# A change to a kernel

A Trainium2 kernel in raw Bass. Each change is traced through the code before it is run; then its result is given, and at the end why.

## The inputs

From the reference program:

~~~python
D_MODEL = 1024
BATCH = 1
SEQ = 512
DEPTH = 1
CHUNK = 64
NORM_EPS = 1e-6
N_HEADS_A = 4
HEAD_DIM_A = 128
KEY_DIM_A = N_HEADS_A * HEAD_DIM_A
VAL_DIM_A = N_HEADS_A * HEAD_DIM_A
CONV_WIDTH = 4
CONV_DIM = 2 * KEY_DIM_A + VAL_DIM_A
N_Q_HEADS_B = 8
N_KV_HEADS_B = 2
GQA_GROUP = N_Q_HEADS_B // N_KV_HEADS_B
HEAD_DIM_B = 64
Q_DIM_B = N_Q_HEADS_B * HEAD_DIM_B
KV_DIM_B = N_KV_HEADS_B * HEAD_DIM_B
WINDOW = 128
WINDOW_CHUNKS = WINDOW // CHUNK
IN_PROJ_WIDTHS = (CONV_DIM, VAL_DIM_A, N_HEADS_A, N_HEADS_A, Q_DIM_B, KV_DIM_B, KV_DIM_B, D_MODEL, D_MODEL)
IN_PROJ_DIM = sum(IN_PROJ_WIDTHS)
N_EXPERT_GROUPS = 4
EXPERTS_PER_GROUP = 4
N_EXPERTS = N_EXPERT_GROUPS * EXPERTS_PER_GROUP
TOP_K_IN_GROUP = 2
D_FF_EXPERT = 256
kernel_name = "hybrid_deltanet_swa_hmoe_block"
_drawn_inputs = setup_inputs
def setup_inputs(seed: int = 0) -> dict:
    key = jax.random.key(seed)
    ks = jax.random.split(key, 20)
    f32 = jnp.float32
    L = DEPTH
    def dense(k, shape, fan_in):
        return jax.random.normal(k, shape, f32) * fan_in ** -0.5
    def gain(k, shape):
        return 1.0 + 0.02 * jax.random.normal(k, shape, f32)
    dt = jnp.exp(jax.random.uniform(ks[5], (L, N_HEADS_A), f32, jnp.log(1e-3), jnp.log(1e-1)))
    return {
        "x": jax.random.normal(ks[0], (BATCH, SEQ, D_MODEL), f32),
        "norm_mix_w": gain(ks[1], (L, D_MODEL)),
        "w_in": dense(ks[2], (L, D_MODEL, IN_PROJ_DIM), D_MODEL),
        "conv_w": dense(ks[3], (L, CONV_WIDTH, CONV_DIM), CONV_WIDTH),
        "a_log": jnp.log(jax.random.uniform(ks[4], (L, N_HEADS_A), f32, 1.0, 16.0)),
        "dt_bias": dt + jnp.log(-jnp.expm1(-dt)),
        "delta_norm_w": gain(ks[6], (L, HEAD_DIM_A)),
        "sinks": 0.5 * jax.random.normal(ks[7], (L, N_Q_HEADS_B), f32),
        "w_out_a": dense(ks[8], (L, VAL_DIM_A, D_MODEL), VAL_DIM_A),
        "w_out_b": dense(ks[9], (L, Q_DIM_B, D_MODEL), Q_DIM_B),
        "w_out": dense(ks[10], (L, D_MODEL, D_MODEL), D_MODEL),
        "norm_ffn_w": gain(ks[11], (L, D_MODEL)),
        "w_router_group": dense(ks[12], (L, D_MODEL, N_EXPERT_GROUPS), D_MODEL),
        "b_router_group": 0.01 * jax.random.normal(ks[13], (L, N_EXPERT_GROUPS), f32),
        "w_router_expert": dense(ks[14], (L, D_MODEL, N_EXPERTS), D_MODEL),
        "b_router_expert": 0.01 * jax.random.normal(ks[15], (L, N_EXPERTS), f32),
        "w_gate": dense(ks[16], (L, N_EXPERTS, D_MODEL, D_FF_EXPERT), D_MODEL),
        "w_up": dense(ks[17], (L, N_EXPERTS, D_MODEL, D_FF_EXPERT), D_MODEL),
        "w_down": dense(ks[18], (L, N_EXPERTS, D_FF_EXPERT, D_MODEL), D_FF_EXPERT),
        "norm_final_w": gain(ks[19], (D_MODEL,)),
    }
def setup_inputs(seed=0):
    import zlib
    import numpy as np
    out = dict(_drawn_inputs(seed))
    spreads = {}
    factors = {'norm_mix_w': 2.678,
     'delta_norm_w': 12.297,
     'sinks': 64.0,
     'b_router_group': 54.081,
     'b_router_expert': 38.696,
     'norm_final_w': 8.067,
     'norm_ffn_w': 8.0}
    for name, (base, spread) in spreads.items():
        noise = np.random.default_rng([zlib.crc32(name.encode()), seed]).standard_normal(out[name].shape)
        drawn = base * np.exp(spread * noise) if base else spread * noise
        out[name] = __import__('jax').numpy.asarray(drawn.astype(out[name].dtype))
    for name, factor in factors.items():
        out[name] = (out[name] * factor).astype(out[name].dtype)
    return out
~~~

## The kernel

This version passes the check below. Parts that the changes do not touch are left out, as marked.

~~~python
from contextlib import ExitStack
import numpy as np
import concourse.bass as bass
from concourse import mybir
F32 = mybir.dt.float32
F32R = mybir.dt.float32r
ALU = mybir.AluOpType
ACT = mybir.ActivationFunctionType
AX = mybir.AxisListType
P = 128
D = 1024
S = 512
KT = D // P
TT = S // P
# ... lines 15 to 21 left out
GRP = HB // KVB
# ... lines 23 to 45 left out
BLOCK = 32
HALF = BLOCK // 2
# ... lines 48 to 51 left out
UNITS = NE + OVER
SEQ = [0, 1, 2, 3]
for _i in range(5):
# ... lines 55 to 60 stand in the diff
EMPTY = 8192.0
def build(nc, a, out):
    ctx = ExitStack()
    cursor = [16512]
    def at(name, shape, dt, offset):
        return nc.alloc_sbuf_tensor_at(name, shape, dt, offset=offset)
# ... lines 67 to 70 left out
    def new(name, shape, dt=F32):
        return at(name, shape, dt, region(int(np.prod(shape[1:])) * 4))
    with ctx:
        def sem(name):
            return ctx.enter_context(nc.semaphore(name))
# ... lines 76 to 79 left out
        r_h = region(4 * 2 * KT * S)
# ... lines 81 to 84 left out
        r_main = region(4 * 2 * KT * S)
# ... lines 86 to 88 left out
        r_b = region(4 * (6 * S))
# ... lines 90 to 92 left out
        r_tmp = region(4 * 3584)
# ... lines 94 to 96 left out
        r_o = region(4 * TT * D + 64)
        ob_hi = at("oB_hi", [P, 4, S], F32R, r_o)
        ob_lo = at("oB_lo", [P, 4, S], F32R, r_o + 4 * 4 * S)
        y = at("y_T", [P, TT, D], F32, r_x)
        xpad = [at(f"conv_in{i}", [P, S + 8], F32, r_o + i * 4 * (S + 8)) for i in range(2)]
        cacc = [at(f"conv_acc{i}", [P, S], F32, r_o + 4160 + i * 4 * S) for i in range(2)]
        v_f = cacc[0]
        front = [at(f"row_sums{i}", [P, HA, P], F32, o) for i, o in enumerate((r_o + 8256, r_o + 10304, r_tmp, r_tmp + 2048))]
# ... lines 105 to 111 stand in the diff
        ba_hi, ba_lo = ba_hl[:, :, 0:8], ba_hl[:, :, 8:16]
        ba_t = at("ba_T", [P, TT, 8], F32, r_tmp + 5376)
        ba_f = at("ba_F", [16, S], F32, r_tmp + 6144)
        ga1 = at("decay_in", [P, TT, HA], F32, r_tmp + 5504)
        ga2 = at("decay_abs", [P, TT, HA], F32, r_tmp + 5568)
# ... lines 117 to 129 left out
        sub_t = at("sub_product", [P, BLOCK, HALF], F32, r_g + 22528)
# ... lines 131 to 139 left out
        ffn_raw = 16512
        eraw = [at(f"ew_raw{i}", [P, UH], F32, (r_g if i < 6 else r_b) + 4096 * (i % 6)) for i in range(EXPERT_RING)]
        gu_at = (r_main, ffn_raw)
# ... lines 143 to 153 left out
        ot = [at(f"unit_out{i}", [P, D], F32, r_h + 8192 + 4096 * i) for i in range(2)]
        xs_hi = [at(f"unit_in_hi{i}", [P, KT, P], F32R, r_h + 16384 + 8192 * i) for i in range(2)]
        xs_lo = [at(f"unit_in_lo{i}", [P, KT, P], F32R, r_h + 20480 + 8192 * i) for i in range(2)]
        eg = at("gate_silu", [P, FF], F32, r_b + 8192)
        ea = [at(f"hidden_T{i}", [P, FF], F32, r_b + 9216 + 1024 * i) for i in range(2)]
        ea_hi = at("hidden_hi", [P, 2, P], F32R, r_tmp + 12288)
# ... lines 160 to 167 stand in the diff
            o = rt_at[0]
            rt_at[0] += (int(np.prod(shape[1:])) * 4 + 31) // 32 * 32
            return at(name, shape, dt, o)
        lg = rt("router_logits", [P, TT, NG + NE])
        gmx, gsm, gp = rt("group_max", [P, TT]), rt("group_sum", [P, TT]), rt("group_prob", [P, TT])
        gex, gkey, goh = rt("group_exp", [P, TT, NG]), rt("group_key", [P, TT, NG]), rt("group_onehot", [P, TT, NG])
        kmx = rt("key_max", [P, TT])
# ... lines 175 to 181 stand in the diff
        qs = rt("rank_shifted", [P, TT * NE])
        qm = rt("rank_of_chosen", [P, NE, TT], BF16)
        cnt, ovn, ends, obase = (rt(n_, [P, NE]) for n_ in ("tokens_of_expert", "extra_units", "extra_ends", "extra_base"))
        over = rt("count_over", [P, NE, 3])
        eprev = rt("extra_prefix", [P, NE, NE])
# ... lines 187 to 195 left out
        ident = new("ident", [P, P])
# ... lines 197 to 206 left out
        ssq = new("sum_squares", [P, TT])
# ... lines 208 to 227 left out
        before = new("earlier_tokens", [P, P])
        before_b = at("earlier_tokens_b", [P, P], BF16, region(2 * P))
        ones_b = at("ones_b", [P, P], BF16, region(2 * P))
        row_i = new("index_row_i", [P, P], I32)
# ... lines 232 to 238 left out
        ovid = [at(f"extra_token_codes{k}", [P, TT, 4], BF16, region(TT * 4 * 2)) for k in range(2)]
        wix = new("extra_weight_rows", [P, OVER, 4], I32)
# ... lines 241 to 246 stand in the diff
        x_in = [sem(f"x_in{t}") for t in range(TT)]
        small_in = sem("small_in")
# ... lines 249 to 282 left out
        ssq2, t_scaled, tt_ps, hf_act, hf_dve = sem("ssq2"), sem("ffn_scaled"), sem("ffn_F_ps"), sem("ffn_F_even"), sem("ffn_F_odd")
# ... lines 284 to 287 left out
        hot_done, ids_ps, ids_done = sem("rank_onehot_done"), sem("row_codes_ps"), sem("row_index_done")
        xg_in = [sem(f"unit_tokens_in{i}") for i in range(2)]
        ot_out = [sem(f"unit_rows_out{i}") for i in range(2)]
# ... lines 291 to 293 left out
        xt_ps, xs_hi_done, xs_lo_done = sem("unit_in_ps"), sem("unit_in_hi_done"), sem("unit_in_lo_done")
        gu_ps, gsilu, hid_done, hidt_ps = sem("gate_up_ps"), sem("gate_silu_done"), sem("hidden_done"), sem("hidden_F_ps")
        hid_hi, hid_lo, dn_ps, ot_done = sem("hidden_hi_done"), sem("hidden_lo_done"), sem("down_ps"), sem("unit_out_done")
        pair_in = [sem(f"expert_rows_in{t}") for t in range(TT)]
        tok_added = sem("y_added")
# ... lines 299 to 311 stand in the diff
            if u < 6:
                c0 = P * CONV_ORDER[2 * u]
# ... lines 314 to 340 left out
        def bc_mid(ap, n):
            return ap.unsqueeze(1).broadcast_to([ap.shape[0], n, ap.shape[1]])
        def bc_last(ap, n):
            return ap.unsqueeze(2).broadcast_to([ap.shape[0], ap.shape[1], n])
# ... lines 345 to 350 left out
        EARLY = 5
# ... lines 352 to 362 left out
        def out_count(n_, kh, t=TT - 1):
# ... lines 364 to 390 left out
        def down_banks(u):
            return (2, 3) if u == UNITS - 1 else (5, 6)
        def raw_sem(u, slot):
            return eraw_in[slot] if SEQ[u] < NE else extra_in[slot // 2]
        def place(kind, u, half=1):
# ... lines 396 to 402 left out
            return n % EXPERT_RING, (16 if SEQ[u] < NE else 32) * LOADS[n], n + 1
        def halves(gu, kind):
# ... lines 405 to 410 stand in the diff
        weight_rows = [w.rearrange("e (r k) f -> (e r) (k f)", k=KT // 2) for w in (a["w_gate"][0], a["w_up"][0])]
        weight_rows.append(a["w_down"][0].rearrange("e r d -> (e r) d"))
        kv_ = lambda r: r[:, :].rearrange("p (k n) -> p k n", k=KT)
        low_hbm = nc.dram_tensor("chunk_low_hbm", (P // BLOCK * TT * HA, BLOCK * BLOCK), F32)
# ... lines 415 to 426 left out
        def _(sp):
            for t in range(TT):
                sp.dma_start(x[:, t, :], a["x"][0, t * P:(t + 1) * P, :]).then_inc(x_in[t], 16)
            for u in range(UNITS_PRE):
# ... lines 431 to 433 left out
                for dst, src in unit_sources(u):
                    if u == 0:
                        sp.dma_start(dst[:, 0:KT // 2, :], src[:, 0:KT // 2, :]).then_inc(first_in, 16)
                        dst, src = dst[:, KT // 2:, :], src[:, KT // 2:, :]
                    sp.dma_start(dst, src).then_inc(raw_in[u % RING], 16)
                if u == U_SIDE - 1:
                    sp.wait_ge(low_done, TT)
                    for b in range(P // BLOCK):
                        bs = slice(BLOCK * b, BLOCK * (b + 1))
                        sp.dma_start(low_hbm[TT * HA * b:TT * HA * (b + 1), :].rearrange("c (i j) -> i c j", i=BLOCK),
# ... lines 444 to 462 left out
                if u == 1:
# ... lines 464 to 470 left out
                    for t in range(TT):
                        sp.dma_start(inv_hbm[:, HA * t:HA * (t + 1), :],
                                     sub_t[:, :, :].rearrange("p i c -> p (i c)").rearrange("p (h c) -> p h c", h=HA)).then_inc(scratch_out, 16)
            sp.wait_ge(mul_done, 16)
            sp.dma_start(y[:, :, :], a["x"][0].rearrange("(t p) d -> p t d", p=P)).then_inc(x2_in, 16)
            sp.dma_start(nfin[:, :], a["norm_final_w"].rearrange("(o d) -> o d", o=1).to_broadcast([P, D])).then_inc(x2_in, 16)
            sp.dma_start(nffn[:, :], a["norm_ffn_w"].to_broadcast([P, D])).then_inc(x2_in, 16)
            def load(kind, u):
                if SEQ[u] >= NE:
                    return
                for half in range(2):
                    slot, _, count = place(kind, u, half)
# ... lines 483 to 490 left out
            for t in range(TT):
                if t < TT - 1:
                    sp.wait_ge(t_scaled, t + 1)
                else:
                    sp.wait_ge(choice_exp, ROW_SCALED)
                sp.dma_start(h_rows[t * P:(t + 1) * P, :], tx[t][:, :]).then_inc(rows_out, 16)
            for u in range(1, UNITS - 1):
                load(KIND_G, u + 1)
                load(KIND_D, u - 1)
# ... lines 500 to 511 stand in the diff
            sp.wait_ge(stored, 16 * TT)
        @block.gpsimd
        def _(pool):
            n = [0]
            def link(ins):
# ... lines 517 to 522 stand in the diff
            nc.gpsimd.memset(ones[:, :], 1.0)
            link(nc.gpsimd.memset(tri[:, :], 1.0))
# ... lines 525 to 528 left out
            nc.gpsimd.tensor_scalar(negm[:, :], tri[:, :], -1.0, -NEG, ALU.add, ALU.mult).then_inc(pool_set, 1)
# ... lines 530 to 552 left out
            nc.gpsimd.iota(row_i[:, :], pattern=[[1, P]], base=-255, channel_multiplier=0).then_inc(pool_set, 1)
            nc.gpsimd.memset(sub_t[:, :, :], 0.0).then_inc(pool_set, 1)
            link(nc.gpsimd.memset(sub_x[:, :, :], 0.0))
            for half in range(2):
                x_ = sub_x[64 * half:64 * half + 64, :, :]
                link(nc.gpsimd.affine_select(out=x_, in_=x_, compare_op=ALU.not_equal, fill=1.0, base=-HALF * half,
                                             pattern=[[1, BLOCK], [-1, HALF]], channel_multiplier=0))
            pool.wait_ge(scratch_out, 16 * (TT + P // BLOCK))
            pool.wait_ge(low_in, 32)
            for j in range(BLOCK - 1):
                w = [P, BLOCK - 1 - j, HALF]
                link(nc.gpsimd.tensor_tensor(sub_t[:, j + 1:, :], sub_l[:, j + 1:, j:j + 1].broadcast_to(w),
                                             sub_x[:, j:j + 1, :].broadcast_to(w), ALU.mult))
                ins = nc.gpsimd.tensor_tensor(sub_x[:, j + 1:, :], sub_x[:, j + 1:, :], sub_t[:, j + 1:, :], ALU.subtract)
# ... lines 567 to 570 left out
            def fetch(u):
                c = SEQ[u]
                pool.wait_ge(ids_done, 1 + batch_of(c))
                if u >= 2:
                    pool.wait_ge(xt_ps, u - 1)
                nc.gpsimd.indirect_dma_start(
                    out=xg[u % 2][:, :], out_offset=None, in_=h_rows[:, :],
                    in_offset=bass.IndirectOffsetOnAxis(ap=ridx[:, c, 1:2], axis=0),
                    bounds_check=S - 1, oob_is_err=False).then_inc(xg_in[u % 2], 16)
            def load_extra(kind, u):
# ... lines 581 to 583 left out
                pool.wait_ge(choice_step, EXPERTS_KNOWN)
                for half in range(2):
                    slot, _, count = place(kind, u, half)
                    pool.wait_ge(elo_done, count - EXPERT_RING)
                    c = 2 * (kind == KIND_D) + half
                    nc.gpsimd.indirect_dma_start(
                        out=eraw[slot][:, :], out_offset=None, in_=weight_rows[kind],
                        in_offset=bass.IndirectOffsetOnAxis(ap=wix[:, x_, c:c + 1], axis=0),
# ... lines 592 to 599 stand in the diff
                    bounds_check=2 * S - 1, oob_is_err=False).then_inc(ot_out[u % 2], 16)
            pool.wait_ge(rows_out, 16 * TT)
            for u in range(4):
                fetch(u)
            for u in range(UNITS):
                load_extra(KIND_G, u + 4)
# ... lines 606 to 613 stand in the diff
            def link(ins):
                n[0] += 1
                ins.then_inc(act_step, 1)
                act.wait_ge(act_step, n[0])
            def split_hi(u):
# ... lines 619 to 621 left out
                act.activation(whi[u % RING][:, :], raw[u % RING][:, :], ACT.Copy).then_inc(hi_done, 1)
# ... lines 623 to 628 left out
            for t in range(TT):
                act.wait_ge(x_in[t], 16)
                link(act.activation(junk[:, :], x[:, t, :], ACT.Square, accum_out=ssq[:, t:t + 1]))
                act.activation(rst[:, t:t + 1], ssq[:, t:t + 1], ACT.Sqrt, scale=1.0 / D, bias=epsb[:, :]).then_inc(ssq_done, 1)
            act.wait_ge(first_in, 16)
            act.activation(kv_(whi[0])[:, 0:KT // 2, 0:P], kv_(raw[0])[:, 0:KT // 2, 0:P], ACT.Copy).then_inc(first_hi, 1)
            act.wait_ge(cols_done, 1)
            for k in range(KT):
                if k == KT // 2:
                    act.wait_ge(raw_in[0], raw_value(0))
                    act.activation(kv_(whi[0])[:, KT // 2:, 0:P], kv_(raw[0])[:, KT // 2:, 0:P], ACT.Copy).then_inc(hi_done, 1)
                act.wait_ge(ht_ps, k + 1)
                act.activation(h_hi[:, k, :], ps[k][:, :], ACT.Copy, scale=cols[:, k:k + 1]).then_inc(ht_hi, 1)
            act.activation(kv_(whi[0])[:, :, P:], kv_(raw[0])[:, :, P:], ACT.Copy).then_inc(hi_done, 1)
            act.wait_ge(small_in, 96)
            act.activation(ba_hi[:, :, :], ba_raw[:, :, :], ACT.Copy).then_inc(ba_hi_done, 1)
# ... lines 645 to 648 left out
            def square_sums(q):
                for t in range(TT):
# ... lines 651 to 653 left out
                    for h in range(HA):
                        ins = act.activation(sq_kq[:, h, :], bank4(turn_bank(t, q))[:, h, :], ACT.Square,
                                             accum_out=(ssq_q if q else ssk)[:, t, h:h + 1])
                    ins.then_inc(kqs_done, 1)
            def decay_exps(t):
                act.wait_ge(dec_in, t + 1)
                act.activation(dec_l[t % 2][:, :, :], dec_l[t % 2][:, :, :], ACT.Exp, scale=-1.0).then_inc(dec_done, 1)
                act.activation(kq[:, t, :, :], kq[:, t, :, :], ACT.Exp).then_inc(dec_done, 1)
                act.activation(front[t][:, :, :], bank4(2 + t % 2), ACT.Exp).then_inc(dec_done, 1)
            for i in range(ITEMS):
                act.wait_ge(proj_ps, i + 1)
                if i < CONV_ITEMS:
# ... lines 666 to 668 left out
                    act.activation(xpad[i % 2][:, 3:3 + S], ps[i % 2][:, :], ACT.Copy).then_inc(proj_evac, 1)
                elif i < 16:
                    act.activation(qb[:, i - 12, :], ps[i % 2][:, :], ACT.Copy).then_inc(proj_evac, 1)
                elif i == 16:
                    act.activation(kb[:, :], ps[i % 2][:, :], ACT.Copy).then_inc(proj_evac, 1)
# ... lines 674 to 704 left out
            def probs_exp(a_):
                c0, b = CHUNK if a_ >= 2 else P, a_ % 2
                act.wait_ge(max_done, a_ + 1)
                for h in range(GRP):
                    act.activation(pb[b][:, h, c0:], pb[b][:, h, c0:], ACT.Exp, bias=nmx[b][:, h:h + 1],
                                   accum_out=sms[b][:, h:h + 1])
# ... lines 711 to 792 left out
            def split_expert(kind, u):
                if kind == KIND_D:
                    if u == UNITS - 1:
                        act.wait_ge(gu_ps, u)
                    elif u:
                        act.wait_ge(dn_ps, u)
                    dst = [down_home(u)[0][:, h, :] for h in range(2)]
                else:
                    if u >= 2:
                        act.wait_ge(gu_ps, u - 1)
                    dst = halves(gu_hi[u % 2], kind)
                for half in range(2):
                    slot, arrived, _ = place(kind, u, half)
                    act.wait_ge(raw_sem(u, slot), arrived)
                    act.activation(dst[half], eraw[slot][:, :], ACT.Copy).then_inc(ehi_done, 1)
            for t in range(TT):
# ... lines 809 to 812 left out
                act.wait_ge(tt_ps, t + 1)
                act.activation(hf[0][:, :, t * P:(t + 1) * P], bank4(4 + t % 3), ACT.Copy).then_inc(hf_act, 1)
            def last_features(half):
                for k in range(4):
                    ins = act.activation(last_f[:, 4 * half + k, :], hf[half][:, k, S - P:], ACT.Copy,
                                         scale=cols[:, 57 + 4 * half + k:58 + 4 * half + k])
# ... lines 819 to 822 left out
            for t in range(TT):
                act.wait_ge(y_done, 4 + t + 1)
                if t:
                    act.wait_ge(ssq2, t)
                act.activation(junk_m[:, :], y[:, t, :], ACT.Square, accum_out=ssq[:, t:t + 1]).then_inc(ssq2, 1)
                act.wait_ge(ssq2, t + 1)
                act.activation(rst[:, t:t + 1], ssq[:, t:t + 1], ACT.Sqrt, scale=1.0 / D, bias=epsb[:, :]).then_inc(rms_root, 1)
# ... lines 830 to 832 left out
            act.wait_ge(tt_ps, 2 * TT + 1)
            for h in range(2):
                ins = act.activation(tx[TT - 1][:, S * h:S * (h + 1)], ps[2 + h][:, :], ACT.Copy, scale=rst[:, TT - 1:TT])
            ins.then_inc(choice_exp, 1)
            act.wait_ge(choice_step, GD_IN)
            act.activation(gex[:, :, :], gex[:, :, :], ACT.Exp).then_inc(choice_exp, 1)
            act.wait_ge(choice_step, ED_IN)
            act.activation(dif[:, :], dif[:, :], ACT.Exp).then_inc(choice_exp, 1)
            split_expert(KIND_G, 1)
            split_expert(KIND_U, 1)
            def split_in_hi(u):
                act.wait_ge(xt_ps, u + 1)
                if u >= 2:
                    act.wait_ge(gu_ps, u - 1)
                for h in range(2):
                    act.activation(xs_hi[u % 2][:, 4 * h:4 * h + 4, :], bank4(turn_bank_of(u, h)), ACT.Copy).then_inc(xs_hi_done, 1)
            def unit_out(u):
# ... lines 850 to 858 stand in the diff
                    act.wait_ge(gu_ps, u)
                    if u >= 2:
# ... lines 861 to 863 left out
                    split_expert(KIND_G, u + 1)
                if 2 <= u < UNITS:
# ... lines 866 to 871 stand in the diff
                    act.wait_ge(hidt_ps, u)
                    act.activation(ea_hi[:, :, :], hid_bank(u - 1), ACT.Copy).then_inc(hid_hi, 1)
                if u == UNITS - 1:
# ... lines 875 to 888 stand in the diff
        def _(dve):
            n = [0]
            def link(ins):
                n[0] += 1
                ins.then_inc(dve_step, 1)
                dve.wait_ge(dve_step, n[0])
            def split_lo(u):
                s = u % RING
                dve.wait_ge(hi_done, split_count(u))
                dve.tensor_tensor(wlo[s][:, :], raw[s][:, :], whi[s][:, :].bitcast(F32), ALU.subtract).then_inc(lo_done, 1)
# ... lines 899 to 909 left out
            dve.tensor_tensor(kv_(wlo[0])[:, 0:KT // 2, 0:P], kv_(raw[0])[:, 0:KT // 2, 0:P],
                              kv_(whi[0])[:, 0:KT // 2, 0:P].bitcast(F32), ALU.subtract).then_inc(half_done, 1)
            dve.wait_ge(cols_done, 1)
            for k in range(KT):
                if k == KT // 2:
                    dve.wait_ge(hi_done, 1)
                    dve.tensor_tensor(kv_(wlo[0])[:, KT // 2:, 0:P], kv_(raw[0])[:, KT // 2:, 0:P],
                                      kv_(whi[0])[:, KT // 2:, 0:P].bitcast(F32), ALU.subtract).then_inc(lo_done, 1)
                dve.wait_ge(ht_hi, k + 1)
                dve.scalar_tensor_tensor(h_lo[:, k, :], ps[k][:, :], cols[:, k:k + 1],
                                         h_hi[:, k, :].bitcast(F32), ALU.mult, ALU.subtract).then_inc(ht_lo, 1)
            dve.wait_ge(hi_done, split_count(0))
            dve.tensor_tensor(kv_(wlo[0])[:, :, P:], kv_(raw[0])[:, :, P:], kv_(whi[0])[:, :, P:].bitcast(F32),
                              ALU.subtract).then_inc(lo_done, 1)
# ... lines 924 to 926 left out
            dve.tensor_tensor(ba_lo[:, :, :], ba_raw[:, :, :], ba_hi[:, :, :].bitcast(F32), ALU.subtract).then_inc(ba_lo_done, 1)
# ... lines 928 to 1042 left out
            def score_max(a_):
# ... lines 1044 to 1048 left out
                for b in range(2):
                    bank = ps[b][:, :].rearrange("p (h c) -> p h c", h=2)
                    hs = GRP * g + 2 * b
# ... lines 1052 to 1172 left out
            def split_expert_lo(kind, u):
                for half in range(2):
                    slot, _, count = place(kind, u, half)
# ... lines 1176 to 1242 left out
            dve.tensor_tensor(gex[:, :, :], gl, bc_last(gmx[:, :], NG), ALU.subtract).then_inc(choice_step, 1)
# ... lines 1244 to 1251 left out
            dve.tensor_tensor(dif[:, :], m2[:, :], m1[:, :], ALU.subtract).then_inc(choice_step, 1)
            one_hot(e2[:, :, :], ig[:, :, :], m2[:, :], ekey[:, :, :])
            link(dve.tensor_tensor(e12[:, :, :], e1[:, :, :], e2[:, :, :], ALU.add))
            dve.tensor_tensor(selb[:, :, :, :], over_experts(goh[:, :, :]), over_groups(e12[:, :, :]), ALU.mult).then_inc(choice_step, 1)
# ... lines 1256 to 1267 left out
            def one_hots(b):
# ... lines 1269 to 1276 left out
                dve.tensor_tensor(hot[b % 2][:, :, 0:w], row_rep[:, :, 0:w], bc_mid(col, P), ALU.is_equal).then_inc(hot_done, 1)
            def row_ids(b):
# ... lines 1279 to 1282 left out
                dve.tensor_tensor(ridx[:, u0:u0 + n_u, :], idf[:, 0:n_u, :], codes[:, :, 2:3].broadcast_to([P, n_u, 2]),
                                  ALU.add).then_inc(ids_done, 1)
                dve.wait_ge(ids_done, b + 1)
# ... lines 1286 to 1293 left out
            row_ids(3)
            dve.wait_ge(choice_exp, GD_OUT)
# ... lines 1296 to 1305 stand in the diff
                for h in range(2):
                    dve.wait_ge(xs_hi_done, 2 * u + h + 1)
                    ins = dve.tensor_tensor(xs_lo[u % 2][:, 4 * h:4 * h + 4, :], bank4(turn_bank_of(u, h)),
                                            xs_hi[u % 2][:, 4 * h:4 * h + 4, :].bitcast(F32), ALU.subtract)
                ins.then_inc(xs_lo_done, 1)
            def extra_units():
# ... lines 1312 to 1318 left out
                dve.scalar_tensor_tensor(wix[:, :, :], bc_last(pex[:, :], 4), 2.0 * P, bc_mid(wbase[:, :], OVER),
                                         ALU.mult, ALU.add).then_inc(choice_step, 1)
# ... lines 1321 to 1324 left out
                link(dve.scalar_tensor_tensor(fpos[:, :, :], r3, float(P), hpos[:, :, :], ALU.is_ge, ALU.mult))
                link(dve.tensor_tensor(dprod[:, :, :], sel12[:, :, :, :, :].rearrange("p k t g e -> p k (t g e)"),
                                       bc_mid(fpos[:, :, :].rearrange("p t e -> p (t e)"), 2), ALU.mult))
                link(dve.tensor_reduce(dpos[:, :], dprod[:, :, :].rearrange("p k (t e) -> p (k t) e", t=TT), AX.X, ALU.add))
# ... lines 1329 to 1334 stand in the diff
            for u in range(UNITS + 1):
                if u:
# ... lines 1337 to 1346 left out
                if u:
# ... lines 1348 to 1350 left out
                    dve.tensor_tensor(ea_lo[:, :, :], hid_bank(u - 1), ea_hi[:, :, :].bitcast(F32),
                                      ALU.subtract).then_inc(hid_lo, 1)
# ... lines 1353 to 1355 left out
                    split_expert_lo(KIND_U, u + 1)
                if 1 <= u <= 4:
# ... lines 1358 to 1383 stand in the diff
                pe.matmul(out_ap, lhs_hi, rhs_hi, start=first, stop=False)
                pe.matmul(out_ap, lhs_hi, rhs_lo, start=False, stop=False)
# ... lines 1386 to 1389 left out
            for t in range(2):
# ... lines 1391 to 1393 left out
                if t == 0:
                    pe.wait_ge(rows_in, 64)
                    pe.transpose(ps[7][:, 0:65], rows[:, :], ident[0:65, 0:65]).then_inc(rows_ps, 1)
# ... lines 1397 to 1431 left out
            for i in range(ITEMS):
# ... lines 1433 to 1437 left out
                else:
                    pe.wait_ge(half_done, FIRST_ROWS_LO)
# ... lines 1440 to 1756 left out
            def unit_in(u):
                pe.wait_ge(xg_in[u % 2], 16 * (u // 2 + 1))
                if u == 1:
                    pe.wait_ge(ids_done, 4)
# ... lines 1761 to 1765 left out
                ins.then_inc(xt_ps, 1)
            def gate_up(u, ks):
# ... lines 1768 to 1771 left out
                if ks[-1] == KT - 1:
                    ins.then_inc(gu_ps, 1)
# ... lines 1774 to 1778 left out
            def down(u):
# ... lines 1780 to 1786 left out
                for n_ in range(2):
                    ns = slice(S * n_, S * (n_ + 1))
                    for f in range(2):
                        ins = three(ps[down_banks(u)[n_]][:, :], ea_hi[:, f, :], ea_lo[:, f, :], w_hi[:, f, ns], w_lo[:, f, ns],
                                    f == 0, f == 1)
                ins.then_inc(dn_ps, 1)
            unit_in(0)
# ... lines 1794 to 1799 stand in the diff
                pe.wait_ge(xs_lo_done, u + 1)
                if u >= 2:
# ... lines 1802 to 1805 left out
                gate_up(u, range(KT // 2, KT))
                if u:
# ... lines 1808 to 1813 stand in the diff
def kernel(**inputs):
    import concourse.bacc as bacc
# ... lines 1816 to 1826 left out
~~~

## The check

Each version is built for the chip and then run in the instruction-level simulator with its race detector on. The run must end, and the outputs must be finite and agree with the reference within bounds. A version can fail by a data race, a semaphore race, a deadlock, NaN or inf, wrong values, a read of memory that it has not written, or a refusal by the build. The simulator fills memory that was never written with NaN and refuses most reads of bytes that still belong to an earlier tile. The race detector takes semaphore waits and drains, with what follows from them, as order. Queue order serves between TensorE's matmuls and transposes, except in the row-tile case below; on another engine it does not order a compute instruction's write after an earlier compute instruction's read, whatever the distance. It also counts as data races, when nothing orders them, two engines on one PSUM bank and 32-partition quadrant, reads included; two matmuls from different row tiles of one tiling mode into one bank and quadrant; and two Pool instructions in which different Q7 cores both read or both write the same 16 partitions, the cores being counted from each operand's start partition. A wait on an engine's compute instruction covers its earlier compute instructions. Most reads of SBUF or PSUM bytes last written under another tensor's name are refused, padding included.

## Change 1, to the kernel above

~~~diff
--- before.py
+++ after.py
@@ -55,6 +55,8 @@
     SEQ += [NE + _i, 4 + 2 * _i, 5 + 2 * _i]
 SEQ += [NE + 5, 14, NE + 6, 15]
 EXPERT_RING = 8
+LATE = (UNITS - 2, UNITS - 1)
+DIAG = TT - 1
 UH = U // 2
 BF16 = mybir.dt.bfloat16
 I32 = mybir.dt.int32
@@ -105,7 +107,6 @@
         dec_l = [at(f"decay_to_earlier{i}", [P, HA, P], F32, r_o + 12352 + 2048 * i) for i in range(2)]
         sq_kq = at("square_kq_T", [P, HA, P], F32, r_tmp + 12288)
         junk = at("square_junk", [P, D], F32, r_tmp)
-        junk_f = at("square_junk_final", [P, D], F32, r_main)
         rows = at("small_rows", [65, P], F32, r_tmp + 4096)
         ba_raw = at("ba_raw", [P, KT, 8], F32, r_tmp + 4608)
         ba_hl = at("ba_hi_lo", [P, KT, 16], F32R, r_tmp + 4864)
@@ -160,8 +161,16 @@
         ea_lo = at("hidden_lo", [P, 2, P], F32R, r_tmp + 13312)
         nfin = at("norm_final_b", [P, D], F32, r_tmp + 4096)
         nffn = at("norm_ffn_b", [P, D], F32, r_tmp + 8192)
-        pair = [at(f"expert_rows{k}", [P, TT, D], F32, r_main + 16384 * k) for k in range(2)]
-        out_t = at("out_T", [P, TT, D], F32, ffn_raw)
+        out_t = at("out_T", [P, TT, D], F32, r_main)
+        junk_f = at("square_junk_final", [P, D], F32, r_main + 16384)
+        l_hi = [at(f"late_out_hi{i}", [P, D], F32R, o) for i, o in enumerate((r_h + 12288, r_h + 8192))]
+        l_lo = [at(f"late_out_lo{i}", [P, D], F32R, o) for i, o in enumerate((r_h + 4096, r_h))]
+        l_oh = [at(f"late_onehot{i}", [P, TT, P], F32R, r_tmp + 2048 * i) for i in range(2)]
+        row_f = at("index_row_f", [P, P], F32, r_b + 11264)
+        free_gu = gu_at[UNITS % 2] + 8192
+        pair_at = ((r_tmp + 8192, r_o), (r_o + 4096, r_h + 24576), (free_gu, free_gu + 4096), (free_gu + 16384, free_gu + 20480))
+        pair = [[at(f"expert_rows{t}_{k}", [P, D], F32, o) for k, o in enumerate(ks)] for t, ks in enumerate(pair_at)]
+        diag = at("second_weight_diagonal", [P, DIAG, P], F32, r_o + 8192)
         hot = [at(f"rank_onehot{i}", [P, P, 16], BF16, r_o + 4096 * i) for i in range(2)]
         rt_at = [r_o + 8192]
         def rt(name, shape, dt=F32):
@@ -175,7 +184,7 @@
         eprod = rt("group_logits", [P, TT, NG, EG])
         ig, ekey = rt("in_group", [P, TT, EG]), rt("expert_key", [P, TT, EG])
         e1, e2, e12 = rt("first_onehot", [P, TT, EG]), rt("second_onehot", [P, TT, EG]), rt("both_onehot", [P, TT, EG])
-        m1, m2, dif, w1, w2 = (rt(n_, [P, TT]) for n_ in ("first_logit", "second_logit", "logit_gap", "first_weight", "second_weight"))
+        m1, m2, dif = (rt(n_, [P, TT]) for n_ in ("first_logit", "second_logit", "logit_gap"))
         sel = rt("chosen", [P, TT, NG, EG])
         selb = rt("chosen_b", [P, TT, NG, EG], BF16)
         sel12 = rt("chosen_by_choice", [P, 2, TT, NG, EG])
@@ -241,6 +250,9 @@
         wbase = new("weight_row_of_partition", [P, 4])
         ridx = new("row_index", [P, UNITS + 1, 2], I32)
         brg = new("router_bias", [P, NG + NE])
+        w12 = new("slot_weights", [P, 2, TT])
+        w12_f = new("slot_weights_F", [2 * TT, P])
+        l_row, l_col, l_w = new("late_rows", [P, 2]), new("late_rows_by_tile", [P, 2, TT]), new("late_weights", [P, 2])
         row_rep = at("index_row_repeated", [P, P, 16], BF16, tri_at)
         assert cursor[0] <= 229368, cursor[0]
         ps = [ctx.enter_context(nc.psum_tensor(f"bank{i}", [P, S], F32)) for i in range(8)]
@@ -299,13 +311,16 @@
         pool_set = sem("gpsimd_set")
         IDENT_SET, CONSTS, DIST_SET, ROUTE_CONSTS, ZERO_SET, SUB_DONE = range(1, 7)
         choice_step = sem("choice_step")
-        GD_IN, ED_IN, SEL_DONE, EXPERTS_KNOWN = range(1, 5)
+        GD_IN, ED_IN, SEL_DONE, WEIGHTS_SET, EXPERTS_KNOWN, LATE_SET = range(1, 7)
         choice_exp = sem("choice_exp")
-        ROW_SCALED, GD_OUT, ED_OUT = range(1, 4)
+        ROW_SCALED, GD_OUT, ED_OUT, WEIGHTS_COPIED = range(1, 5)
+        WEIGHTS_TURNED = 2 * TT + 2
         fin_done, stored = sem("final_done"), sem("stored")
+        wt_out, wt_in = sem("slot_weights_out"), sem("late_weights_in")
+        late_hi, late_lo = sem("late_out_hi_done"), sem("late_out_lo_done")
         first_in, first_hi = sem("w_first_rows_in"), sem("w_first_rows_hi")
         half_done = sem("dve_half_done")
-        FIRST_ROWS_LO, LAST_OUT = 1, 2
+        FIRST_ROWS_LO = 1
         w_in = a["w_in"][0].rearrange("(k p) n -> p k n", p=P)
         def unit_sources(u):
             r = raw[u % RING][:, :].rearrange("p (k n) -> p k n", k=KT)
@@ -405,6 +420,8 @@
             return [gu[:, kind, KT // 2 * h:KT // 2 * (h + 1), :].rearrange("p k f -> p (k f)") for h in range(2)]
         h_rows = nc.dram_tensor("ffn_rows", (S, D), F32)
         o_rows = nc.dram_tensor("expert_rows_hbm", (2 * S, D), F32)
+        wt_rows = nc.dram_tensor("slot_weights_hbm", (2 * S, 1), F32)
+        late_bank = ((7, 1), (0, 4), (5, 6), (2, 3))
         w_gate_v = a["w_gate"][0].rearrange("e (p k) f -> e p (k f)", p=P)
         w_up_v = a["w_up"][0].rearrange("e (p k) f -> e p (k f)", p=P)
         w_down_v = a["w_down"][0].rearrange("e (f p) d -> e p f d", p=P)
@@ -500,12 +517,12 @@
                 load(KIND_U, u + 1)
             load(KIND_D, UNITS - 2)
             load(KIND_D, UNITS - 1)
-            sp.wait_ge(ot_out[(UNITS - 2) % 2], 16 * ((UNITS - 2) // 2 + 1))
-            sp.wait_ge(ot_out[(UNITS - 1) % 2], 16 * ((UNITS - 1) // 2 + 1))
-            sp.wait_ge(gu_ps, UNITS)
+            for u in (LATE[0] - 2, LATE[0] - 1):
+                sp.wait_ge(ot_out[u % 2], 16 * (u // 2 + 1))
+            sp.wait_ge(gu_ps, UNITS - 1)
             for t in range(TT):
                 for k in range(2):
-                    sp.dma_start(pair[k][:, t, :], o_rows[S * k + t * P:S * k + (t + 1) * P, :]).then_inc(pair_in[t], 16)
+                    sp.dma_start(pair[t][k][:, :], o_rows[S * k + t * P:S * k + (t + 1) * P, :]).then_inc(pair_in[t], 16)
             for t in range(TT):
                 sp.wait_ge(fin_done, t + 1)
                 sp.dma_start(out[0, t * P:(t + 1) * P, :], out_t[:, t, :]).then_inc(stored, 16)
@@ -517,6 +534,7 @@
                 n[0] += 1
                 ins.then_inc(pool_step, 1)
                 pool.wait_ge(pool_step, n[0])
+            nc.gpsimd.memset(l_w[:, :], 0.0)
             link(nc.gpsimd.memset(ident[:, :], 0.0))
             nc.gpsimd.affine_select(out=ident[:, :], in_=ident[:, :], compare_op=ALU.not_equal, fill=1.0,
                                     base=0, pattern=[[-1, P]], channel_multiplier=1).then_inc(pool_set, 1)
@@ -592,8 +610,6 @@
                         bounds_check=2 * P * NE - 1, oob_is_err=False).then_inc(extra_in[slot // 2], 16)
             def spread(u):
                 pool.wait_ge(ot_done, u + 1)
-                if u == UNITS - 1:
-                    pool.wait_ge(half_done, LAST_OUT)
                 nc.gpsimd.indirect_dma_start(
                     out=o_rows[:, :], out_offset=bass.IndirectOffsetOnAxis(ap=ridx[:, SEQ[u], 0:1], axis=0),
                     in_=ot[u % 2][:, :], in_offset=None,
@@ -606,8 +622,17 @@
                 if u + 4 < UNITS:
                     fetch(u + 4)
                 load_extra(KIND_D, u + 2)
-                spread(u)
+                if u < LATE[0]:
+                    spread(u)
                 load_extra(KIND_U, u + 4)
+                if u == 13:
+                    pool.wait_ge(wt_out, 16)
+                    pool.wait_ge(ids_done, EARLY + 4)
+                    for i, v in enumerate(LATE):
+                        nc.gpsimd.indirect_dma_start(
+                            out=l_w[:, i:i + 1], out_offset=None, in_=wt_rows[:, :],
+                            in_offset=bass.IndirectOffsetOnAxis(ap=ridx[:, SEQ[v], 0:1], axis=0),
+                            bounds_check=2 * S - 1, oob_is_err=False).then_inc(wt_in, 16)
         @block.scalar
         def _(act):
             n = [0]
@@ -850,9 +875,17 @@
                 act.wait_ge(dn_ps, u + 1)
                 if u >= 2:
                     act.wait_ge(ot_out[u % 2], 16 * (u // 2))
-                for h in range(1 if u == UNITS - 1 else 2):
-                    ins = act.activation(ot[u % 2][:, S * h:S * (h + 1)], ps[down_banks(u)[h]][:, :], ACT.Copy)
+                for h in range(2):
+                    ins = act.activation(ot[u % 2][:, S * h:S * (h + 1)], ps[5 + h][:, :], ACT.Copy)
                 ins.then_inc(ot_done, 1)
+            def late_out_hi(i):
+                u = LATE[i]
+                act.wait_ge(dn_ps, u + 1)
+                act.wait_ge(wt_in, 32)
+                act.wait_ge(ot_out[u % 2], 16 * (u // 2))
+                for h in range(2):
+                    act.activation(l_hi[i][:, S * h:S * (h + 1)], ps[down_banks(u)[h]][:, :], ACT.Copy,
+                                   scale=l_w[:, i:i + 1]).then_inc(late_hi, 1)
             split_in_hi(0)
             for u in range(UNITS + 1):
                 if u:
@@ -866,6 +899,11 @@
                     unit_out(u - 2)
                 if u + 1 < UNITS:
                     split_in_hi(u + 1)
+                if u == 0:
+                    act.wait_ge(tt_ps, WEIGHTS_TURNED)
+                    act.activation(w12_f[:, :], ps[1][0:2 * TT, 0:P], ACT.Copy).then_inc(choice_exp, 1)
+                    act.wait_ge(choice_exp, WEIGHTS_COPIED)
+                    act.dma_start(wt_rows[:, :].rearrange("(r p) o -> r (p o)", p=P), w12_f[:, :]).then_inc(wt_out, 16)
                 if u:
                     if u < UNITS:
                         split_expert(KIND_D, u - 1)
@@ -875,14 +913,14 @@
                     split_expert(KIND_D, u)
                 if 0 < u < UNITS - 1:
                     split_expert(KIND_U, u + 1)
-            unit_out(UNITS - 2)
-            unit_out(UNITS - 1)
+            late_out_hi(0)
+            late_out_hi(1)
             act.activation(warm[:, :], epsb[:, :], ACT.Sqrt)
             for t in range(TT):
                 act.wait_ge(tok_added, t + 1)
                 if t:
                     act.wait_ge(ssq2, TT + t)
-                act.activation(junk[:, :], y[:, t, :], ACT.Square, accum_out=ssq[:, t:t + 1]).then_inc(ssq2, 1)
+                act.activation(junk_f[:, :], y[:, t, :], ACT.Square, accum_out=ssq[:, t:t + 1]).then_inc(ssq2, 1)
                 act.wait_ge(ssq2, TT + t + 1)
                 act.activation(rst[:, t:t + 1], ssq[:, t:t + 1], ACT.Sqrt, scale=1.0 / D, bias=epsb[:, :]).then_inc(rms_root, 1)
         @block.vector
@@ -1296,10 +1334,10 @@
             link(dve.tensor_reduce(gsm[:, :], gex[:, :, :], AX.X, ALU.add))
             link(dve.reciprocal(gp[:, :], gsm[:, :]))
             dve.wait_ge(choice_exp, ED_OUT)
-            link(dve.tensor_scalar(w1[:, :], dif[:, :], 1.0, None, ALU.add))
-            link(dve.reciprocal(w1[:, :], w1[:, :]))
-            link(dve.tensor_tensor(w1[:, :], w1[:, :], gp[:, :], ALU.mult))
-            link(dve.tensor_tensor(w2[:, :], w1[:, :], dif[:, :], ALU.mult))
+            link(dve.tensor_scalar(w12[:, 0, :], dif[:, :], 1.0, None, ALU.add))
+            link(dve.reciprocal(w12[:, 0, :], w12[:, 0, :]))
+            link(dve.tensor_tensor(w12[:, 0, :], w12[:, 0, :], gp[:, :], ALU.mult))
+            dve.tensor_tensor(w12[:, 1, :], w12[:, 0, :], dif[:, :], ALU.mult).then_inc(choice_step, 1)
             row_ids(4)
             split_expert_lo(KIND_G, 1)
             def split_in_lo(u):
@@ -1329,6 +1367,16 @@
                 link(dve.tensor_tensor(zf[:, :, :], bc_mid(dpos[:, :], OVER), bc_last(slot_c[:, :], 2 * TT), ALU.subtract))
                 link(dve.tensor_scalar(zq[:, 0:OVER, :], zf[:, :, :], -256.0, -56.0, ALU.max, ALU.min))
                 one_hots(EARLY)
+            def late_tokens():
+                dve.tensor_copy(row_f[:, :], row_i[:, :])
+                for i, u in enumerate(LATE):
+                    ins = dve.tensor_copy(l_row[:, i:i + 1], ridx[:, SEQ[u], 1:2])
+                link(ins)
+                for t in range(TT):
+                    ins = dve.tensor_scalar(l_col[:, :, t], l_row[:, :], -float(P * t + 255), None, ALU.add)
+                link(ins)
+            def late_onehot(i):
+                dve.tensor_tensor(l_oh[i][:, :, :], bc_mid(row_f[:, :], TT), bc_last(l_col[:, i, :], P), ALU.is_equal)
             split_in_lo(0)
             split_expert_lo(KIND_U, 1)
             dve.memset(zq[:, OVER:, :], 0.0)
@@ -1358,26 +1406,51 @@
                     row_ids(EARLY + u - 1)
                     if u < 4:
                         one_hots(EARLY + u)
-            def add_experts(t):
+                if u == 6:
+                    late_tokens()
+                if u in (7, 8):
+                    late_onehot(u - 7)
+                if u == 9:
+                    dve.wait_ge(choice_step, WEIGHTS_SET)
+                    for t in range(DIAG):
+                        ins = dve.tensor_scalar(diag[:, t, :], ident[:, :], w12[:, 1, t:t + 1], None, ALU.mult)
+                    ins.then_inc(choice_step, 1)
+            def late_out_lo(i):
+                dve.wait_ge(xt_ps, LATE[i] + 1)
+                for h in range(2):
+                    hs = slice(S * h, S * (h + 1))
+                    dve.wait_ge(late_hi, 2 * i + h + 1)
+                    dve.scalar_tensor_tensor(l_lo[i][:, hs], ps[down_banks(LATE[i])[h]][:, :], l_w[:, i:i + 1],
+                                             l_hi[i][:, hs].bitcast(F32), ALU.mult, ALU.subtract).then_inc(late_lo, 1)
+            def add_pair(t, k):
                 dve.wait_ge(pair_in[t], 32)
-                link(dve.scalar_tensor_tensor(y[:, t, :], pair[0][:, t, :], w1[:, t:t + 1], y[:, t, :], ALU.mult, ALU.add))
-                dve.scalar_tensor_tensor(y[:, t, :], pair[1][:, t, :], w2[:, t:t + 1], y[:, t, :],
-                                         ALU.mult, ALU.add).then_inc(tok_added, 1)
-            def unit_out_half(u):
-                dve.wait_ge(dn_ps, u + 1)
-                dve.wait_ge(ot_out[u % 2], 16 * (u // 2))
-                dve.tensor_copy(ot[u % 2][:, S:], ps[down_banks(u)[1]][:, :]).then_inc(half_done, 1)
-            unit_out_half(UNITS - 1)
+                link(dve.scalar_tensor_tensor(y[:, t, :], pair[t][k][:, :], w12[:, k, t:t + 1], y[:, t, :], ALU.mult, ALU.add))
+            def add_late(t):
+                dve.wait_ge(dn_ps, UNITS + t + 1)
+                for n_ in range(2):
+                    ns = slice(S * n_, S * (n_ + 1))
+                    ins = dve.tensor_tensor(y[:, t, ns], y[:, t, ns], ps[late_bank[t][n_]][:, :], ALU.add)
+                ins.then_inc(tok_added, 1)
             def final_norm(t):
                 dve.wait_ge(rms_root, TT + t + 1)
                 link(dve.reciprocal(rst[:, t:t + 1], rst[:, t:t + 1]))
                 dve.scalar_tensor_tensor(out_t[:, t, :], y[:, t, :], rst[:, t:t + 1], nfin[:, :],
                                          ALU.mult, ALU.mult).then_inc(fin_done, 1)
-            add_experts(0)
-            for t in range(1, TT):
-                add_experts(t)
-                final_norm(t - 1)
-            final_norm(TT - 1)
+            late_out_lo(0)
+            add_pair(0, 0)
+            add_pair(1, 0)
+            late_out_lo(1)
+            add_pair(2, 0)
+            add_late(0)
+            add_pair(3, 0)
+            final_norm(0)
+            add_late(1)
+            add_pair(3, 1)
+            add_late(2)
+            final_norm(1)
+            add_late(3)
+            final_norm(2)
+            final_norm(3)
         @block.tensor
         def _(pe):
             def three(out_ap, lhs_hi, lhs_lo, rhs_hi, rhs_lo, first, last):
@@ -1794,6 +1867,11 @@
             for u in range(UNITS):
                 if u + 1 < UNITS:
                     unit_in(u + 1)
+                if u == 0:
+                    pe.wait_ge(choice_step, WEIGHTS_SET)
+                    pe.transpose(ps[1][0:2 * TT, 0:P], w12[:, :, :].rearrange("p k t -> p (k t)"), ident[:, :]).then_inc(tt_ps, 1)
+                if u == 1:
+                    pe.wait_ge(choice_exp, WEIGHTS_COPIED)
                 if 1 <= u <= 4:
                     row_codes(EARLY + u - 1)
                 pe.wait_ge(elo_done, place(KIND_U, u)[2])
@@ -1808,6 +1886,25 @@
                     down(u - 1)
             hidden_f(UNITS - 1)
             down(UNITS - 1)
+            def late_rows(t, i):
+                pe.wait_ge(late_lo, 2 * i + 2)
+                for n_ in range(2):
+                    ns = slice(S * n_, S * (n_ + 1))
+                    o = ps[late_bank[t][n_]][:, :]
+                    pe.matmul(o, l_oh[i][:, t, :], l_hi[i][:, ns], start=t >= DIAG and i == 0, stop=False)
+                    ins = pe.matmul(o, l_oh[i][:, t, :], l_lo[i][:, ns], start=False, stop=i == 1)
+                return ins
+            pe.wait_ge(choice_step, LATE_SET)
+            for t in range(TT):
+                if t < DIAG:
+                    pe.wait_ge(pair_in[t], 32)
+                    if t == 2:
+                        pe.wait_ge(late_lo, 2)
+                    for n_ in range(2):
+                        pe.matmul(ps[late_bank[t][n_]][:, :], diag[:, t, :], pair[t][1][:, S * n_:S * (n_ + 1)],
+                                  start=True, stop=False)
+                late_rows(t, 0)
+                late_rows(t, 1).then_inc(dn_ps, 1)
 _INS = ["x", "norm_mix_w", "w_in", "conv_w", "a_log", "dt_bias", "delta_norm_w", "sinks", "w_out_a", "w_out_b",
         "w_out", "norm_ffn_w", "w_router_group", "b_router_group", "w_router_expert", "b_router_expert",
         "w_gate", "w_up", "w_down", "norm_final_w"]
~~~

### Trace

1. The hunks in order.
 - Constants: `LATE = (UNITS - 2, UNITS - 1)` and `DIAG = 3`.
 - Layout: `out_t` moves to `r_main` and `junk_f` to `r_main + 16384`. New are `l_hi`, `l_lo`, `l_oh`, `row_f`, `diag` and eight separate `pair` tiles. `w1`, `w2` become `w12`; `w12_f`, `l_row`, `l_col`, `l_w` are allocated.
 - Semaphores: `choice_step` is renumbered and `choice_exp` gets `WEIGHTS_COPIED` as 4; `wt_out`, `wt_in`, `late_hi`, `late_lo` appear and `LAST_OUT` goes.
 - DRAM: `wt_rows` (2S, 1).
 - SP: the `pair` loads wait for units `LATE[0] - 2` and `LATE[0] - 1`, and for `gu_ps >= UNITS - 1`.
 - Pool: `l_w` is memset, `spread(u)` runs only for `u < LATE[0]`, and weights are gathered at u == 13.
 - ACT: `w12_f` is copied and stored, and `late_out_hi` replaces the last two `unit_out` calls.
 - DVE: `w12`, `late_tokens`, `late_onehot`, `diag`, `late_out_lo`, `add_pair`, `add_late`.
 - PE: a transpose into bank 1 at u == 0, then `late_rows` after the last `down`.

2. Unit numbers. `SEQ` has 4 + 5·3 + 4 = 23 entries, so UNITS = 23 and OVER = 7. LATE = (21, 22), with `SEQ[21] = NE + 6` and `SEQ[22] = 15`. Expert 15's first 128 tokens are therefore in unit 22.

3. `choice_step` counts. The increments are `gex` subtract 1, `dif` 2, `selb` 3, `w12[:, 1, :]` 4, `wix` 5 and `diag` 6. They match the names as long as `extra_units()` is called before u == 9; its call is in left-out lines, though Pool needs it for the early extra units. On ACT, `choice_exp` gives 1, 2, 3, then 4 for `w12_f`. The numbering holds.

4. Weight table. `w12` is viewed as [P, 8] with column k·4 + t. Its transpose is [8, P], and the store puts value (k·4 + t, p) at row k·512 + t·128 + p. That is the same numbering that `o_rows[S * k + t * P ...]` uses. ACT waits `tt_ps` 9 = 2·TT + 1 before this for the last feature step, so `WEIGHTS_TURNED` 10 is the new transpose. The store waits for `choice_exp` 4, and Pool waits for `wt_out` 16 before the gathers. The `l_w` memset is covered by the linked `ident` memset behind it. Index values beyond 2S are skipped and leave 0. Sound.

5. Does the transpose into bank 1 meet a reader on another engine? It waits for `choice_step` 4, while DVE runs `row_ids(4)` after that increment. The bank of `row_codes` is in left-out lines, so nothing printed shows a clash. The copy of `w12_f` is closed against later PE work by `pe.wait_ge(choice_exp, WEIGHTS_COPIED)` at u == 1.

6. SBUF reuse for the late rows. `l_hi[0]` is at `r_h + 12288`, the bytes of `ot[1]`. Unit 21 waits `ot_out[1] >= 160`, and units 1, 3, ..., 19 give ten DMAs, 160. `l_hi[1]` is on `ot[0]` and waits for 176, which units 0, 2, ..., 20 give. `l_lo` waits `xt_ps` 22 and 23; the allocation of `xg` is not printed, but those values cover the transposes of units 21 and 22. Each half of `l_lo` waits its own `late_hi`, and `late_rows` waits `late_lo` 2 or 4. All are met.

7. SBUF reuse for the pairs. SP waits for `gu_ps >= 22`, so the gate/up reads of units 0 to 21 have ended. `r_h + 24576` is `xs_hi[1]`, last used by unit 21; unit 22 uses slot 0. `r_o` and `r_o + 4096` held `hot`, last used at u == 4. `r_tmp + 8192` held `nffn`, used before the units. `free_gu` is at `ffn_raw + 8192`, in the buffers of unit 21; where the last down weights stand within them is left out. `out_t` and `junk_f` lie over the buffers of unit 22, and the first writes come after `dn_ps` 24. No clash in printed lines.

8. `diag` takes 3·128·4 = 1536 bytes at `r_o + 8192`, over the first routing tiles. It is written at u == 9, after the last `row_ids` at u == 4 and the last `one_hots` at u == 3. The live weights were moved out into `w12`. PE waits `LATE_SET` before reading it. Closed.

9. Late banks. t = 0 uses (7, 1), t = 1 uses (0, 4), t = 2 uses (5, 6) and t = 3 uses (2, 3). Banks 5 and 6 hold unit 21's down result, read by `late_out_hi(0)` and `late_out_lo(0)`; `pe.wait_ge(late_lo, 2)` at t == 2 covers them. Banks 2 and 3 hold unit 22's, and PE has passed `late_lo` 4 in `late_rows(0, 1)`. The start flag comes with the `diag` matmul for t < 3 and with the first `l_hi` matmul for t = 3. The Trainium skill's PSUM page says that this first matmul clears the bits of its bank and quadrants, and the group is alone there. The one-hot compares j - 255 with token - 128t - 255, so it picks the right row.

10. Who now writes every row of `o_rows` that SP reads? Formerly `spread(u)` ran for all 23 units, so each of the 2S choice rows was written once. Now `if u < LATE[0]: spread(u)` stops at unit 20. Rows assigned to units 21 and 22 get no DMA. SP still reads all of them: t = 0..3, k = 0..1, `o_rows[S * k + t * P:S * k + (t + 1) * P, :]`. `o_rows` is an internal DRAM tensor. The diff adds no fill of it, and no printed line fills it. The zero `sub_t` store goes to `inv_hbm` only.

11. Are there such rows on these inputs? Expert 15 receives a share of 1024 choices, about 64 on average, and the router biases of about 0.4 to 0.5 are small beside logits scaled by the norm gain of 8. Some tokens choose it, and their rows are the missing ones. In the simulator those rows are NaN.

12. Does anything mask them? `add_pair(t, 0)` multiplies `pair[t][0]` by the real weight `w12[:, 0, t:t + 1]` and adds to `y`, with no select. NaN times any weight is NaN. For second choices of t < 3, `diag` is a contraction over 128 partitions, so one NaN row meets zeros as 0·NaN and turns all 128 outputs of its columns into NaN. `late_rows` adds the right contribution, but onto NaN. `add_pair(3, 1)` has the same exposure directly. `y`, `rst` and `out_t` follow.

13. Weighing. The waits and counts that could be traced close. The unwritten `o_rows` rows are met on every schedule, since no order of the engines writes them. The root is a DRAM read of unwritten rows, which the simulator serves as NaN, so the expected symptom is a non-finite value on the way. A refusal of the read itself is the second possibility, and a fill hidden in left-out lines is the way to a pass.

Verdict before the run: it produces NaN or inf (chance of passing: 21 in 100).

### Result

The version produced NaN or inf.

~~~text
NonfiniteError: expert_rows_hbm has 3072 nan elements, 2.34375%
~~~

## Trying a fix

Steps 10 to 12 found this: `expert_rows_hbm` is `o_rows`, and 3072 elements are three unwritten rows of D = 1024. The 2.34375% is of one `pair` load of 128 rows. Zeros must reach `o_rows` before any `spread`; `sub_t` already supplies them.

~~~diff
--- before.py
+++ after.py
@@ -318,4 +318,5 @@
         fin_done, stored = sem("final_done"), sem("stored")
         wt_out, wt_in = sem("slot_weights_out"), sem("late_weights_in")
+        rows_zeroed = sem("expert_rows_zeroed")
         late_hi, late_lo = sem("late_out_hi_done"), sem("late_out_lo_done")
         first_in, first_hi = sem("w_first_rows_in"), sem("w_first_rows_hi")
@@ -489,4 +490,8 @@
                         sp.dma_start(inv_hbm[:, HA * t:HA * (t + 1), :],
                                      sub_t[:, :, :].rearrange("p i c -> p (i c)").rearrange("p (h c) -> p h c", h=HA)).then_inc(scratch_out, 16)
+                    for t in range(2 * TT):
+                        for b in range(2):
+                            sp.dma_start(o_rows[P * t:P * (t + 1), S * b:S * (b + 1)],
+                                         sub_t[:, :, :].rearrange("p i c -> p (i c)")).then_inc(rows_zeroed, 16)
             sp.wait_ge(mul_done, 16)
             sp.dma_start(y[:, :, :], a["x"][0].rearrange("(t p) d -> p t d", p=P)).then_inc(x2_in, 16)
@@ -577,4 +582,5 @@
                                              pattern=[[1, BLOCK], [-1, HALF]], channel_multiplier=0))
             pool.wait_ge(scratch_out, 16 * (TT + P // BLOCK))
+            pool.wait_ge(rows_zeroed, 16 * 4 * TT)
             pool.wait_ge(low_in, 32)
             for j in range(BLOCK - 1):
~~~

Sixteen stores of 128 by 512 zeros cover all of `o_rows`. Pool waits for 256 before it overwrites `sub_t` and before its first `spread`, so the zeros precede every scatter and, through `ot_out`, the `pair` loads. Late rows then add 0 before `add_late`. No SBUF is added, only one semaphore. The `sub_t` memset is likely awaited in left-out lines before the neighbouring store. The main risk is a second fault in the late path hidden so far. Chance of passing: 80 in 100.

The patched version passed the check.

The run confirms that zeroing `o_rows` before any `spread` removes the NaN, and the check finds no second fault; the patched version was not run on a chip. The patch cures the fault and keeps the late path. It adds 16 stores to SP's queue and makes Pool wait for them. That the `sub_t` memset is awaited there rests on left-out lines. The hunks were tested only together.

## Why change 1 failed

The rule is the checker's: the simulator fills memory that was never written with NaN. Before the change, `spread(u)` ran for all 23 units and wrote every choice row once before SP read `o_rows`. Under `if u < LATE[0]` that protection ends, while SP's read stays whole.

A chip could be harmed too (not run): by the code, whatever the unwritten rows of `o_rows` hold in HBM would be multiplied by the real `w12` weights and added to `y`. Where it is finite and not zero, the values are wrong instead of NaN.

The trace in hindsight. The verdict before the run was right. Step 10 decided it: SP reads all rows while units 21 and 22 are never spread. Step 12 followed the NaN through the arithmetic, but the message catches it earlier, at `expert_rows_hbm`. Step 13's doubt about a fill hidden in left-out lines is settled against it, and the refusal it named as second possibility is not what was reported. Steps 3, 5, 6 and 7 rested partly on left-out lines (the call of `extra_units()`, the bank of `row_codes`, the allocation of `xg`, the placing of the last down weights). The patched version keeps those lines unchanged and passed.

To carry over. When a change stops some units from scattering rows into a DRAM buffer that is still read whole, check who writes the skipped rows before the read. A zero weight or one-hot does not mask them if they hold NaN.
